# A change to a kernel

A Trainium2 kernel in Tile for eight cores. Each change is traced through the code before it is run; then its result is given, and at the end why.

## The inputs

From the reference program:

~~~python
D_MODEL = 2048
BATCH = 1
SEQ = 512
DEPTH = 1
HEAD_DIM = 64
N_HEADS_A = 16
N_HEADS_B = 16
N_KV_B = 2
REP_B = N_HEADS_B // N_KV_B
D_A = N_HEADS_A * HEAD_DIM
D_B = N_HEADS_B * HEAD_DIM
D_KV_B = N_KV_B * HEAD_DIM
D_MIX = D_A + D_B
IN_COLS = 3 * D_A + D_B + 2 * D_KV_B
N_ALIBI = N_HEADS_A + N_HEADS_B
DILATED_CFG = ((128, 1), (512, 4), (2048, 16))
SWA_WINDOW = 128
BLK = 128
D_FF = -(-(8 * D_MODEL) // (3 * 256)) * 256
EPS = 1e-6
kernel_name = "hybrid_dilated_swa_sink_alibi"
_drawn_inputs = setup_float32
def setup_float32(seed: int = 0) -> dict:
    key = jax.random.key(0)
    ks = jax.random.split(key, 12)
    f32 = jnp.float32
    x = jax.random.normal(ks[0], (BATCH, SEQ, D_MODEL), f32)
    attn_norm = 1.0 + 0.05 * jax.random.normal(ks[1], (DEPTH, D_MODEL), f32)
    w_in = jax.random.normal(ks[2], (DEPTH, D_MODEL, IN_COLS), f32) * D_MODEL ** -0.5
    sinks = 0.5 * jax.random.normal(ks[3], (DEPTH, N_HEADS_B), f32)
    out_norm_a = 1.0 + 0.05 * jax.random.normal(ks[4], (DEPTH, D_A), f32)
    out_norm_b = 1.0 + 0.05 * jax.random.normal(ks[5], (DEPTH, D_B), f32)
    w_out = jax.random.normal(ks[6], (DEPTH, D_MIX, D_MODEL), f32) * D_MIX ** -0.5
    ffn_norm = 1.0 + 0.05 * jax.random.normal(ks[7], (DEPTH, D_MODEL), f32)
    w_gate = jax.random.normal(ks[8], (DEPTH, D_MODEL, D_FF), f32) * D_MODEL ** -0.5
    w_up = jax.random.normal(ks[9], (DEPTH, D_MODEL, D_FF), f32) * D_MODEL ** -0.5
    w_down = jax.random.normal(ks[10], (DEPTH, D_FF, D_MODEL), f32) * D_FF ** -0.5
    final_norm = 1.0 + 0.05 * jax.random.normal(ks[11], (D_MODEL,), f32)
    return {"x": x, "attn_norm": attn_norm, "w_in": w_in, "sinks": sinks,
            "out_norm_a": out_norm_a, "out_norm_b": out_norm_b, "w_out": w_out,
            "ffn_norm": ffn_norm, "w_gate": w_gate, "w_up": w_up, "w_down": w_down,
            "final_norm": final_norm}
def setup_float32(seed=0):
    import zlib
    import numpy as np
    out = dict(_drawn_inputs(seed))
    spreads = {}
    factors = {}
    for name, (base, spread) in spreads.items():
        noise = np.random.default_rng([zlib.crc32(name.encode()), seed]).standard_normal(out[name].shape)
        drawn = base * np.exp(spread * noise) if base else spread * noise
        out[name] = __import__('jax').numpy.asarray(drawn.astype(out[name].dtype))
    for name, factor in factors.items():
        out[name] = (out[name] * factor).astype(out[name].dtype)
    return out
def setup_inputs():
    return {k: jnp.asarray(v).astype(jnp.bfloat16) for k, v in setup_float32(0).items()}
~~~

## The kernel

This version passes the check below. Parts that the changes do not touch are left out, as marked.

~~~python
import contextlib
import numpy as np
from concourse import mybir
import concourse.bass as bass
from concourse.masks import make_identity
ALL = ("core_a", "core_b", "hbm")
BF = mybir.dt.bfloat16
F32 = mybir.dt.float32
ACT = mybir.ActivationFunctionType
ALU = mybir.AluOpType
AX = mybir.AxisListType
ET = mybir.EngineType
EPS = 1e-6
NEG = -1e30
D = 2048
# ... lines 16 to 27 left out
def tables():
# ... lines 29 to 31 left out
    mult = ((dist <= 128).astype(np.float64) + (dist % 4 == 0) + (dist % 16 == 0)) * (dist >= 0)
    lnm = np.where(mult > 0, np.log(np.maximum(mult, 1e-9)), NEG).astype(np.float32)
# ... lines 34 to 37 left out
    return lnm, np.broadcast_to(sl[:, None, :], (8, 128, 4)).astype(np.float32).copy()
def weave(dense, light):
    n, m = len(dense), len(light)
    i = 0
    for j, f in enumerate(light):
        f()
        upto = (j + 1) * n // m
        while i < upto:
            dense[i]()
            i += 1
    while i < n:
        dense[i]()
        i += 1
def kernel(tc, ins, outs):
    nc = tc.nc
    G = [list(range(8))]
    x = ins["x"][0]
    w_in = ins["w_in"][0]
    out = outs[0][0]
    lnm_np, sl_np = tables()
    lnm_d = nc.inline_tensor(lnm_np, name="lnm")
    sl_d = nc.inline_tensor(sl_np, name="slopes")
    def after(later, earlier):
# ... lines 61 to 67 stand in the diff
        attn = attn_cm.__enter__()
        psum = st.enter_context(tc.psum_pool(name="ps", bufs=1))
        early_cm = tc.sbuf_pool(name="early", bufs=1)
        early = early_cm.__enter__()
        nbufs = {"mm": 3, "S": 2, "PT": 2, "po": 1}
        def bank(tag, shape, dt=F32):
            return psum.tile(shape, dt, tag=tag, name=tag, bufs=nbufs[tag])
        GX = pool.tile([128, 8, 1040], BF, name="GX")
        GK = pool.tile([128, 8, 192], BF, name="GK")
# ... lines 77 to 87 stand in the diff
            sem = sems.pop(0)
            inc = cc.remote_dma_broadcast_einops(dst.bitcast(F32), src.bitcast(F32), remote_sem=sem, repeat=pattern,
                                                 sizes=sizes)
# ... lines 91 to 120 stand in the diff
            nc.sync.dma_start(out=wkv[:, 8 * kc:8 * kc + 8, :], in_=wv[:, 8 * kc:8 * kc + 8, 4096:4352])
# ... lines 122 to 137 stand in the diff
                    d = nc.sync.dma_start(out=w[:, 8 * q:8 * q + 8, :],
# ... lines 139 to 144 stand in the diff
        make_identity(nc, idf[:])
        onf = pool.tile([128, 128], F32, name="onf")
        nc.vector.memset(onf[:], 1.0)
        onb = pool.tile([128, 1], BF, name="onb")
        nc.vector.memset(onb[:], 1.0)
        mhalf = pool.tile([128, 4], F32, name="mhalf")
        nc.vector.memset(mhalf[:], -0.5)
        gc = pool.tile([128, 20], F32, name="gc")
        def rstd_from(dst, src, n):
            w = int(np.prod(dst.shape[1:]))
            nc.gpsimd.tensor_scalar(out=dst, in0=src, scalar1=1.0 / n, scalar2=EPS, op0=ALU.mult, op1=ALU.add)
            nc.gpsimd.tensor_tensor(out=dst, in0=dst, in1=mhalf[:, 0:w], op=ALU.pow)
        def bc_rows(dst, rstd, n):
            ps = bank("S", [128, 128 * n])
            for t in range(n):
                dg = rot.tile([128, 128], F32, name="dg")
                nc.vector.tensor_scalar(out=dg[:], in0=idf[:], scalar1=rstd[:, t:t + 1], scalar2=None, op0=ALU.mult)
                nc.tensor.matmul(ps[:, t * 128:(t + 1) * 128], onf[:], dg[:], start=True, stop=True)
            nc.scalar.copy(out=dst, in_=ps[:])
        nc.gpsimd.iota(dist, pattern=[[-1, 512]], base=384, channel_multiplier=1,
                       allow_small_or_imprecise_dtypes=True)
# ... lines 166 to 174 stand in the diff
                                        op0=ALU.mult)
                nc.gpsimd.affine_select(out=mB[h][:], in_=mB[h][:], compare_op=ALU.is_ge, fill=NEG, base=128,
# ... lines 177 to 183 stand in the diff
        qTb, kTb = [attn.tile([128, 512], BF, name=n) for n in ("qTb", "kTb")]
        vB = attn.tile([128, 256], BF, name="vB")
        acc = {}
        def x_tr(kc, hf):
            def f():
                tp = bank("PT", [128, 4, 256], BF)
                for k in range(4):
                    for t in range(2):
                        nc.tensor.transpose(tp[:, k, t * 128:(t + 1) * 128],
                                            xs[:, 2 * hf + t, (4 * kc + k) * 128:(4 * kc + k + 1) * 128], idb[:])
# ... lines 194 to 214 stand in the diff
                    acc["qk"], acc["v"] = bank("mm", [128, 2, 256]), bank("mm", [128, 2, 128])
                qk, v = acc["qk"], acc["v"]
                for k in range(4 * kc, 4 * kc + 4):
                    r = xT[:, k, 256 * hf:256 * hf + 256]
                    nc.tensor.matmul(qk[:, 0, :], wA[0][:, k, :], r, start=k == 0, stop=k == 15, skip_group_check=True)
                    nc.tensor.matmul(qk[:, 1, :], wA[1][:, k, :], r, start=False, stop=k == 15, skip_group_check=True)
                    for t in range(2):
                        nc.tensor.matmul(v[:, t, :], xT[:, k, 256 * hf + t * 128:256 * hf + (t + 1) * 128],
                                         wA[2][:, k, :], start=(k == 0 and t == 0), stop=k == 15,
# ... lines 224 to 230 stand in the diff
                    for t in range(2):
                        nc.scalar.mul(vA[:, 256 * hf + t * 128:256 * hf + (t + 1) * 128], v[:, t, :],
                                      rstd1[:, 2 * hf + t:2 * hf + t + 1])
            return f
        wkk = early.tile([128, 16, 2, 64], BF, name="wkk")
        wvv = early.tile([128, 16, 64], BF, name="wvv")
        xTo = early.tile([128, 16, 128], BF, name="xTo")
        skv = attn.tile([128, 192], BF, name="skv")
        def kv_prep():
            gpid = nc.gpsimd.partition_id()
            grp = gpid // 4
            tl = gpid % 4
            for kc in range(2):
                ks = slice(8 * kc, 8 * kc + 8)
                for dup in range(2):
                    nc.gpsimd.tensor_copy(out=wkk[:, ks, dup, :], in_=wkv[:, ks, bass.ds(grp * 64, 64)])
                nc.gpsimd.tensor_copy(out=wvv[:, ks, :], in_=wkv[:, ks, bass.ds(grp * 64 + 128, 64)])
                nc.gpsimd.tensor_copy(out=xTo[:, ks, :], in_=xT[:, ks, bass.ds(tl * 128, 128)])
        def kv_mm():
            ps = bank("mm", [128, 192])
            for k in range(16):
                nc.tensor.matmul(ps[:, 0:128], wkk[:, k, :, :].rearrange("p a b -> p (a b)"), xTo[:, k, :],
                                 start=k == 0, stop=k == 15, skip_group_check=True)
                nc.tensor.matmul(ps[:, 128:192], xTo[:, k, :], wvv[:, k, :], start=False, stop=k == 15,
                                 skip_group_check=True)
            nc.vector.tensor_copy(out=skv[:], in_=ps[:])
            bcast(GK[:], skv[:], "R p f -> S p R f")
        def kv_take():
            grp = nc.vector.partition_id() // 4
            nc.vector.tensor_tensor(out=kTb[:].rearrange("p (t f) -> p t f", t=4), in0=GK[:, bass.ds(grp * 4, 4), 0:128],
                                    in1=r1bc[:].rearrange("p (t f) -> p t f", t=4), op=ALU.mult)
            nc.vector.tensor_tensor(out=vB[:].rearrange("p (t f) -> p t f", t=4), in0=GK[:, bass.ds(grp * 4, 4), 128:192],
                                    in1=rstd1[:].unsqueeze(2).to_broadcast([128, 4, 64]), op=ALU.mult)
        def q_b(c, hf):
            def f():
                if c == 0:
                    acc["qb"] = bank("mm", [128, 256])
                for k in range(8 * c, 8 * c + 8):
                    nc.tensor.matmul(acc["qb"][:], wA[3][:, k, :], xT[:, k, 256 * hf:256 * hf + 256], start=k == 0,
                                     stop=k == 15)
                if c == 1:
                    hs = slice(256 * hf, 256 * hf + 256)
                    nc.vector.scalar_tensor_tensor(out=qTb[:, hs], in0=acc["qb"][:], scalar=0.125, in1=r1bc[:, hs],
                                                   op0=ALU.mult, op1=ALU.mult)
            return f
        trig = {}
        def attention(is_a, hf):
            q, k, v = (qT, kT, vA) if is_a else (qTb, kTb, vB)
            go, gcol = (0, 16) if is_a else (520, 17)
            st8 = {}
            def s1(t):
                def f():
# ... lines 283 to 312 stand in the diff
                    k0, nb, nk, Ps = st8[t]
                    pt = bank("PT", [128, 2, nk], BF)
                    for h in range(2):
                        for b in range(nb):
                            nc.tensor.transpose(pt[:, h, b * 128:(b + 1) * 128], Ps[h][:, b * 128:(b + 1) * 128], idb[:])
                    pts = attn.tile([128, 2, 512], BF, name="pts", bufs=2)
                    nc.vector.tensor_copy(out=pts[:, 0, 0:nk], in_=pt[:, 0, :])
                    nc.scalar.copy(out=pts[:, 1, 0:nk], in_=pt[:, 1, :])
                    st8[t] = (k0, nb, pts)
                return f
            def s3(t):
                def f():
                    k0, nb, pts = st8[t]
                    if t % 2 == 0:
                        st8["sq"] = attn.tile([128, 256], BF, name="sq", bufs=2)
                        st8["sd"] = attn.tile([128, 2, 130], BF, name="sd", bufs=4)
                    sq, sd = st8["sq"], st8["sd"]
                    po = bank("po", [128, 128])
                    for h in range(2):
                        hp = slice(64 * h, 64 * h + 64)
                        for b in range(nb):
                            kb = k0 + b
                            vv = (v[:, kb * 128 + 64 * h:kb * 128 + 64 * h + 64] if is_a
                                  else v[:, kb * 64:kb * 64 + 64])
                            nc.tensor.matmul(po[hp, :], vv, pts[:, h, b * 128:(b + 1) * 128], start=b == 0,
                                             stop=b == nb - 1)
                    i = t % 2
                    nc.scalar.activation(out=sq[:, 128 * i:128 * i + 128], in_=po[:], func=ACT.Square)
                    nc.vector.tensor_scalar(out=sd[:, i, 0:128], in0=po[:], scalar1=gc[:, gcol:gcol + 1], scalar2=None,
                                            op0=ALU.mult)
                return f
            def s4():
                sq, sd = st8["sq"], st8["sd"]
                pq = bank("S", [128, 2])
                for i in range(2):
                    nc.tensor.matmul(pq[:, i:i + 1], sq[:, 128 * i:128 * i + 128], onb[:], start=True, stop=True)
                nc.scalar.copy(out=sd[:, :, 128:130].bitcast(F32).rearrange("p t o -> p (t o)"), in_=pq[:])
# ... lines 350 to 402 stand in the diff
            for t in (2 * hf, 2 * hf + 1):
                nc.vector.reduce_sum(out=rstd2[:, t:t + 1],
                                     in_=G2[:, :, t, 256:258].bitcast(F32).rearrange("p r o -> p (r o)"), axis=AX.X)
            ts = slice(2 * hf, 2 * hf + 2)
            rstd_from(rstd2[:, ts], rstd2[:, ts], D)
            bc_rows(r2bc[:, hf, :], rstd2[:, ts], 2)
        def up(j, hf, lp, wr):
            st8 = {}
            def rhs(k):
                return G2[:, k // 2, 2 * hf:2 * hf + 2, (k % 2) * 128:(k % 2) * 128 + 128]
            def mm(i, k0):
                def f():
                    if i == 0 and k0 == 0:
                        st8["p"] = bank("mm", [128, 2, 256] if j < 5 else [128, 1, 256])
                    w = wr if j == 5 else wgu[("w_gate", "w_up")[i], j // 2]
                    for k in range(k0, k0 + 8):
                        lw = w[:, k, :] if j == 5 else w[:, k, (j % 2) * 128:(j % 2) * 128 + 128]
                        nc.tensor.matmul(st8["p"][:, i, :].rearrange("p (t f) -> p t f", t=2), lw, rhs(k),
                                         start=k == 0, stop=k == 15)
                return f
            def fin():
                p = st8["p"]
                n = 128 if j < 5 else 64
                sl = lp.tile([128, 256], BF, name="sl")
                ac = lp.tile([128, 256], BF, name="ac", bufs=3)
                hs = slice(256 * hf, 256 * hf + 256)
# ... lines 429 to 443 left out
                else:
                    bcast(AR[:, :, hs], ac[0:64], "R (a b) f -> S (R a) b f", {"a": 16, "b": 4})
            ps = [mm(0, 0), mm(0, 8)] + ([mm(1, 0), mm(1, 8)] if j < 5 else [])
            last = ps.pop()
            return ps + [lambda: (last(), fin())]
        s3 = pool.tile([128, 4, 258], BF, name="s3")
        rf = pool.tile([128, 4], F32, name="rf")
        def down(t, lp, wd):
            pd = bank("mm", [128, 256])
            ts = slice(t * 128, (t + 1) * 128)
            for j in range(5):
                for r in range(8):
                    nc.tensor.matmul(pd[:], AC[:, j, r, ts], wd[:, j, r, :], start=(j == 0 and r == 0), stop=False)
            for b in range(4):
                nc.tensor.matmul(pd[:], AR[:, b, ts], wd[:, 5, b, :], start=False, stop=b == 3)
            x2 = lp.tile([128, 256], F32, name="x2")
            nc.vector.tensor_tensor(out=x2[:], in0=pd[:], in1=x1[:, t, :], op=ALU.add)
            junk = rot.tile([128, 1024], BF, name="junk", bufs=2)
            nc.scalar.activation(out=junk[:, 0:256], in_=x2[:], func=ACT.Square, accum_out=s3[:, t, 256:258].bitcast(F32))
            nc.vector.tensor_tensor(out=s3[:, t, 0:256], in0=x2[:], in1=gf[:], op=ALU.mult)
            bcast(GX[:, :, 258 * t:258 * t + 258], s3[:, t, :], "R p f -> S p R f")
        def finish(t, lp):
            nc.vector.reduce_sum(out=rf[:, t:t + 1],
                                 in_=GX[:, :, 258 * t + 256:258 * t + 258].bitcast(F32).rearrange("p r o -> p (r o)"),
                                 axis=AX.X)
            rstd_from(rf[:, t:t + 1], rf[:, t:t + 1], D)
            ot = lp.tile([128, 8, 256], BF, name="ot")
# ... lines 471 to 541 stand in the diff
~~~

## The check

Each version is built for the chip and then run in the instruction-level simulator with its race detector on. The run must end, and the outputs must be finite and agree with the reference within bounds. A version can fail by a data race, a semaphore race, a deadlock, NaN or inf, wrong values, a read of memory that it has not written, or a refusal by the build. The simulator fills memory that was never written with NaN and refuses most reads of bytes that still belong to an earlier tile. Tile gives a tile its slot at its first write; tiles of one tag take their slots in the order in which the code first writes them, while other ready work may be reordered; a deadlock over slots is found when the kernel is built.

## Change 1, to the kernel above

~~~diff
--- before.py
+++ after.py
@@ -61,7 +61,7 @@
         tc.add_manual_dep(later.ins, earlier.ins.name,
                           mybir.DependencyInfo(mybir.DependencyClass.Sync, mybir.DependencyReason.DATA), reason="order")
     with contextlib.ExitStack() as st:
-        st.enter_context(tc.manual_schedule(engines={ET.PE}))
+        st.enter_context(tc.manual_schedule(engines={ET.PE, ET.DVE, ET.Activation, ET.Pool, ET.SP}))
         pool = st.enter_context(tc.sbuf_pool(name="sb", bufs=1))
         rot = st.enter_context(tc.sbuf_pool(name="rot", bufs=3))
         attn_cm = tc.sbuf_pool(name="attn", bufs=1, side="right")
@@ -77,11 +77,14 @@
         G2 = pool.tile([128, 8, 4, 258], BF, name="G2")
         AC = pool.tile([128, 5, 8, 512], BF, name="AC")
         AR = pool.tile([128, 4, 512], BF, name="AR")
-        flat = AC[:].rearrange("p j r f -> p (j r f)")
-        xs = flat[:, 0:8192].rearrange("p (t d) -> p t d", t=4)
-        xT = flat[:, 8192:16384].rearrange("p (k s) -> p k s", k=16)
+        wd = pool.tile([128, 6, 8, 256], BF, name="wd")
+        wdf = wd[:].rearrange("p j r f -> p (j r f)")
+        xs = wdf[:, 0:8192].rearrange("p (t d) -> p t d", t=4)
+        wkv = wdf[:, 8192:12288].rearrange("p (k c) -> p k c", k=16)
+        xT = AC[:].rearrange("p j r f -> p (j r f)")[:, 0:8192].rearrange("p (k s) -> p k s", k=16)
+        g2f = G2[:].rearrange("p r t f -> p (r t f)")
         cc = st.enter_context(
-            tc.collective(replica_groups=G, shared_outs=[t[:] for t in (GX, GK, G2, AC, AR)], sems=23)
+            tc.collective(replica_groups=G, shared_outs=[t[:] for t in (GX, GK, G2, AC, AR)], sems=25)
         )
         sems = list(cc.sems)
         def bcast(dst, src, pattern, sizes=None):
@@ -91,30 +94,37 @@
             trig = cc.last_trigger
             cc.wait_inc(sem, inc, acquire=[dst])
             return trig
-        pid = nc.sync.partition_id()
         xv = x.rearrange("(t p) d -> p t d", p=128)
-        wA = [early.tile([128, 16, 128], BF, name=f"wA{i}") for i in range(4)]
-        wkv = flat[:, 16384:20480].rearrange("p (k c) -> p k c", k=16)
+        wA = [g2f[:, 2048 * i:2048 * i + 2048].rearrange("p (k c) -> p k c", k=16) for i in range(3)]
+        wA.append(early.tile([128, 16, 128], BF, name="wqb")[:])
         wv = w_in.rearrange("(k p) c -> p k c", p=128)
         gains = early.tile([20, 128], BF, name="gains")
         aux = AR[:].rearrange("p b f -> p (b f)").bitcast(F32)
         lnm, dist = aux[:, 0:512], aux[:, 512:1024]
         slc = pool.tile([128, 4], F32, name="slc")
         snk = pool.tile([128, 2], BF, name="snk")
-        for kc in range(4):
+        def ld_x0(kc):
             nc.sync.dma_start(out=xs[:, 0:2, kc * 512:(kc + 1) * 512], in_=xv[:, 0:2, kc * 512:(kc + 1) * 512])
-            if kc == 0:
-                nc.scalar.dma_start(out=gains[0:16, :], in_=ins["attn_norm"][0].rearrange("(k p) -> k p", p=128))
-                nc.scalar.dma_start(out=gains[16:17, :], in_=ins["out_norm_a"][:, :])
-                nc.scalar.dma_start(out=gains[17:18, :], in_=ins["out_norm_b"][:, :])
-                nc.scalar.dma_start(out=gains[18:20, :], in_=ins["ffn_norm"][0].rearrange("(k p) -> k p", p=128))
+        def ld_wa(kc):
             for i in range(3):
                 nc.sync.dma_start(out=wA[i][:, 4 * kc:4 * kc + 4, :],
                                   in_=wv[:, 4 * kc:4 * kc + 4, bass.ds(pid * 128 + 1024 * i, 128)])
-            if kc == 1:
-                nc.sync.dma_start(out=lnm, in_=lnm_d[:, :])
-                nc.sync.dma_start(out=slc[:], in_=sl_d[bass.ds(pid, 1), :, :].rearrange("o p f -> (o p) f"))
-                nc.sync.dma_start(out=snk[:], in_=ins["sinks"][:, :].to_broadcast([128, 2]))
+        ld_x0(0)
+        nc.scalar.dma_start(out=gains[0:16, :], in_=ins["attn_norm"][0].rearrange("(k p) -> k p", p=128))
+        nc.scalar.dma_start(out=gains[16:17, :], in_=ins["out_norm_a"][:, :])
+        nc.scalar.dma_start(out=gains[17:18, :], in_=ins["out_norm_b"][:, :])
+        nc.scalar.dma_start(out=gains[18:20, :], in_=ins["ffn_norm"][0].rearrange("(k p) -> k p", p=128))
+        pid = nc.sync.partition_id()
+        ld_wa(0)
+        ld_x0(1)
+        ld_wa(1)
+        ld_x0(2)
+        ld_x0(3)
+        ld_wa(2)
+        ld_wa(3)
+        nc.sync.dma_start(out=lnm, in_=lnm_d[:, :])
+        nc.sync.dma_start(out=slc[:], in_=sl_d[bass.ds(pid, 1), :, :].rearrange("o p f -> (o p) f"))
+        nc.sync.dma_start(out=snk[:], in_=ins["sinks"][:, :].to_broadcast([128, 2]))
         for kc in range(2):
             nc.sync.dma_start(out=xs[:, 2:4, kc * 1024:(kc + 1) * 1024], in_=xv[:, 2:4, kc * 1024:(kc + 1) * 1024])
         for kc in range(2):
@@ -122,16 +132,19 @@
         for kc in range(2):
             nc.sync.dma_start(out=wA[3][:, 8 * kc:8 * kc + 8, :],
                               in_=wv[:, 8 * kc:8 * kc + 8, bass.ds(pid * 128 + 3072, 128)])
+        wo = pool.tile([128, 16, 256], BF, name="wo")
         xo = pool.tile([128, 4, 256], BF, name="xo")
-        nc.sync.dma_start(out=xo[:], in_=xv[:, :, bass.ds(pid * 256, 256)])
-        wo = pool.tile([128, 16, 256], BF, name="wo")
-        nc.sync.dma_start(out=wo[:], in_=ins["w_out"][0].rearrange("(k p) c -> p k c", p=128))
         gf = pool.tile([128, 256], BF, name="gf")
-        nc.sync.dma_start(out=gf[:], in_=ins["final_norm"][:].rearrange("(o c) -> o c", o=1).to_broadcast([128, 256]))
+        def ld_wo():
+            for q in range(2):
+                nc.sync.dma_start(out=wo[:, 8 * q:8 * q + 8, :],
+                                  in_=ins["w_out"][0].rearrange("(k p) c -> p k c", p=128)[:, 8 * q:8 * q + 8, :])
+            nc.sync.dma_start(out=xo[:], in_=xv[:, :, bass.ds(pid * 256, 256)])
+            nc.sync.dma_start(out=gf[:], in_=ins["final_norm"][:].rearrange("(o c) -> o c", o=1).to_broadcast([128, 256]))
         wgu = {}
-        def load_up_block(b, p, gate=None):
+        def load_up_block(b, p, gate, names=("w_gate", "w_up")):
             lo, hi = 256 * b, min(704, 256 * b + 256)
-            for n in ("w_gate", "w_up"):
+            for n in names:
                 w = p.tile([128, 16, hi - lo], BF, name=f"{n}{b}", bufs=1)
                 wgu[n, b] = w
                 for q in range(2):
@@ -139,6 +152,8 @@
                                           in_=ins[n][0].rearrange("(k p) c -> p k c", p=128)[:, 8 * q:8 * q + 8, lo:hi])
                     if gate is not None:
                         after(d, gate)
+        warm = pool.tile([128, 512], BF, name="warm")
+        nc.vector.memset(warm[:], 0.5)
         idb = pool.tile([128, 128], BF, name="idb")
         make_identity(nc, idb[:])
         idf = pool.tile([128, 128], F32, name="idf")
@@ -166,9 +181,14 @@
         mA = [attn.tile([128, 512], F32, name=f"mA{h}") for h in range(2)]
         mB = [attn.tile([128, 256], F32, name=f"mB{h}") for h in range(2)]
         nsk = pool.tile([128, 2], F32, name="nsk")
+        LB0 = [attn.tile([128, 129], F32, name=f"LBz{h}") for h in range(2)]
+        LB = [[attn.tile([128, 257], F32, name=f"LB{h}{i}") for i in range(2)] for h in range(2)]
         def biases():
             nc.vector.tensor_scalar(out=nsk[:], in0=snk[:], scalar1=-1.0, scalar2=None, op0=ALU.mult)
             for h in range(2):
+                nc.vector.tensor_copy(out=LB0[h][:, 128:129], in_=nsk[:, h:h + 1])
+                for i in range(2):
+                    nc.vector.tensor_copy(out=LB[h][i][:, 256:257], in_=nsk[:, h:h + 1])
                 nc.vector.scalar_tensor_tensor(out=mA[h][:], in0=dist, scalar=slc[:, h:h + 1], in1=lnm,
                                                op0=ALU.mult, op1=ALU.add)
                 nc.gpsimd.tensor_scalar(out=mB[h][:], in0=dist[:, 256:512], scalar1=slc[:, 2 + h:3 + h], scalar2=None,
@@ -177,7 +197,7 @@
                                         pattern=[[-1, 256]], channel_multiplier=1)
                 nc.gpsimd.affine_select(out=mB[h][:], in_=mB[h][:], compare_op=ALU.is_ge, fill=NEG, base=-1,
                                         pattern=[[1, 256]], channel_multiplier=-1)
-        ssq = pool.tile([128, 4, 2], F32, name="ssq")
+        ssq = pool.tile([128, 4, 4], F32, name="ssq")
         rstd1 = pool.tile([128, 4], F32, name="rstd1")
         r1bc = attn.tile([128, 512], F32, name="r1bc")
         qT, kT, vA = [attn.tile([128, 512], BF, name=n) for n in ("qTa", "kTa", "vA")]
@@ -194,21 +214,24 @@
                 for k in range(4):
                     kk = 4 * kc + k
                     o = xT[:, kk, 256 * hf:256 * hf + 256]
-                    if k % 2 == 0 or hf == 1:
+                    if k < 2 or (hf == 1 and k == 2):
                         nc.vector.tensor_scalar(out=o, in0=tp[:, k, :], scalar1=gc[:, kk:kk + 1], scalar2=None,
                                                 op0=ALU.mult)
                     else:
                         nc.scalar.mul(o, tp[:, k, :], gc[:, kk:kk + 1])
-                if kc % 2 == 1:
-                    for t in range(2):
-                        junk = rot.tile([128, 1024], BF, name="junk", bufs=2)
-                        nc.scalar.activation(out=junk[:], in_=xs[:, 2 * hf + t, (kc - 1) * 512:(kc + 1) * 512],
-                                             func=ACT.Square, accum_out=ssq[:, 2 * hf + t, kc // 2:kc // 2 + 1])
-                if kc == 3:
-                    ts = slice(2 * hf, 2 * hf + 2)
-                    nc.vector.reduce_sum(out=rstd1[:, ts], in_=ssq[:, ts, :], axis=AX.X)
-                    rstd_from(rstd1[:, ts], rstd1[:, ts], D)
             return f
+        def x_sq(hf, kc, n):
+            for t in range(2):
+                junk = rot.tile([128, 1024], BF, name="junk", bufs=2)
+                nc.scalar.activation(out=junk[:, 0:512 * n], in_=xs[:, 2 * hf + t, kc * 512:(kc + n) * 512],
+                                     func=ACT.Square, accum_out=ssq[:, 2 * hf + t, kc:kc + 1])
+        def x_rstd(hf):
+            ts = slice(2 * hf, 2 * hf + 2)
+            if hf == 0:
+                nc.vector.reduce_sum(out=rstd1[:, ts], in_=ssq[:, ts, :], axis=AX.X)
+            else:
+                nc.vector.reduce_sum(out=rstd1[:, ts], in_=ssq[:, ts, 0:3:2], axis=AX.X)
+            rstd_from(rstd1[:, ts], rstd1[:, ts], D)
         def qkv_a(kc, hf):
             def f():
                 if kc == 0:
@@ -224,7 +247,6 @@
                                          skip_group_check=True)
                 if kc == 3:
                     hs = slice(256 * hf, 256 * hf + 256)
-                    bc_rows(r1bc[:, hs], rstd1[:, 2 * hf:2 * hf + 2], 2)
                     nc.vector.scalar_tensor_tensor(out=qT[:, hs], in0=qk[:, 0, :], scalar=0.125, in1=r1bc[:, hs],
                                                    op0=ALU.mult, op1=ALU.mult)
                     nc.vector.tensor_tensor(out=kT[:, hs], in0=qk[:, 1, :], in1=r1bc[:, hs], op=ALU.mult)
@@ -283,30 +305,42 @@
                     k0 = 0 if is_a else max(0, t - 1)
                     nb = t + 1 - k0
                     nk = nb * 128
-                    st8[t] = (k0, nb, nk, [])
+                    nm = rot.tile([128, 2], F32, name="nm", bufs=4)
+                    ss = rot.tile([128, 2], F32, name="ss", bufs=4)
+                    sps, Ls, Ps = [], [], []
                     for h in range(2):
                         hp = slice(64 * h, 64 * h + 64)
                         sp = bank("S", [128, 512])
                         nc.tensor.matmul(sp[:, 0:nk], q[hp, t * 128:(t + 1) * 128], k[hp, k0 * 128:k0 * 128 + nk],
                                          start=True, stop=True)
-                        L = attn.tile([128, 513], F32, name="L", bufs=4)
-                        nm = rot.tile([128, 1], F32, name="nm", bufs=8)
-                        ss = rot.tile([128, 1], F32, name="ss", bufs=8)
+                        sps.append(sp)
+                    for h in range(2):
                         if is_a:
+                            L = attn.tile([128, 512], F32, name="L", bufs=4)
                             bias, init, ne = mA[h][:, 512 - nk:512], 3e38, nk
                         else:
+                            L = LB0[h] if t == 0 else LB[h][t % 2]
                             bias, init, ne = mB[h][:, 256 - nk:256], nsk[:, h:h + 1], nk + 1
-                            nc.gpsimd.tensor_copy(out=L[:, nk:nk + 1], in_=nsk[:, h:h + 1])
-                        nc.vector.tensor_tensor_reduce(out=L[:, 0:nk], in0=sp[:, 0:nk], in1=bias, scale=-1.0,
-                                                       scalar=init, op0=ALU.add, op1=ALU.min, accum_out=nm[:])
+                        nc.vector.tensor_tensor_reduce(out=L[:, 0:nk], in0=sps[h][:, 0:nk], in1=bias, scale=-1.0,
+                                                       scalar=init, op0=ALU.add, op1=ALU.min,
+                                                       accum_out=nm[:, h:h + 1])
                         P = attn.tile([128, 513], BF, name="P", bufs=4)
-                        nc.scalar.activation(out=P[:, 0:ne], in_=L[:, 0:ne], func=ACT.Exp, bias=nm[:], scale=-1.0,
-                                             accum_out=ss[:])
-                        nc.vector.reciprocal(out=ss[:], in_=ss[:])
+                        nc.scalar.activation(out=P[:, 0:ne], in_=L[:, 0:ne], func=ACT.Exp, bias=nm[:, h:h + 1],
+                                             scale=-1.0, accum_out=ss[:, h:h + 1])
+                        Ps.append(P)
+                    st8[t] = (k0, nb, nk, Ps, ss)
+                return f
+            def s1b(t):
+                def f():
+                    k0, nb, nk, Ps, ss = st8[t]
+                    nc.vector.reciprocal(out=ss[:], in_=ss[:])
+                    Pns = []
+                    for h in range(2):
                         Pn = attn.tile([128, 512], BF, name="Pn", bufs=4)
-                        nc.vector.tensor_scalar(out=Pn[:, 0:nk], in0=P[:, 0:nk], scalar1=ss[:], scalar2=None,
-                                                op0=ALU.mult)
-                        st8[t][3].append(Pn)
+                        nc.vector.tensor_scalar(out=Pn[:, 0:nk], in0=Ps[h][:, 0:nk], scalar1=ss[:, h:h + 1],
+                                                scalar2=None, op0=ALU.mult)
+                        Pns.append(Pn)
+                    st8[t] = (k0, nb, nk, Pns)
                 return f
             def s2(t):
                 def f():
@@ -350,53 +384,57 @@
                 gw = GX[:, :, go + 260 * hf:go + 260 * hf + 260]
                 trig[is_a, hf] = bcast(gw, sd[:].rearrange("p t f -> p (t f)"), "R p f -> S p R f")
             a, b = 2 * hf, 2 * hf + 1
-            return [s1(a), s1(b), s2(a), s3(a), s2(b), s3(b), s4]
+            return [s1(a), s1b(a), s1(b), s2(a), s1b(b), s3(a), s2(b), s3(b), s4]
         x1 = pool.tile([128, 4, 256], F32, name="x1")
-        rab = pool.tile([128, 4, 2], F32, name="rab")
+        rab = pool.tile([128, 2, 4], F32, name="rab")
         def w_out(hf):
             st8 = {}
             def part(t, i):
                 def f():
-                    if i == 0:
-                        st8[t] = bank("mm", [128, 2, 256])
+                    if t % 2 == 0:
+                        st8[i] = bank("mm", [128, 2, 256])
                     for r in range(8):
                         o = 520 * i + 130 * t
-                        nc.tensor.matmul(st8[t][:, i, :], GX[:, r, o:o + 128], wo[:, 8 * i + r, :], start=r == 0,
+                        nc.tensor.matmul(st8[i][:, t % 2, :], GX[:, r, o:o + 128], wo[:, 8 * i + r, :], start=r == 0,
                                          stop=r == 7)
                 return f
+            def stats(i):
+                def f():
+                    for t in (2 * hf, 2 * hf + 1):
+                        o = 520 * i + 130 * t + 128
+                        nc.vector.reduce_sum(out=rab[:, i, t:t + 1],
+                                             in_=GX[:, :, o:o + 2].bitcast(F32).rearrange("p r o -> p (r o)"), axis=AX.X)
+                    ts = slice(2 * hf, 2 * hf + 2)
+                    rstd_from(rab[:, i, ts], rab[:, i, ts], 1024)
+                return f
+            def fin_a(t):
+                def f():
+                    nc.vector.scalar_tensor_tensor(out=x1[:, t, :], in0=st8[0][:, t % 2, :], scalar=rab[:, 0, t:t + 1],
+                                                   in1=xo[:, t, :], op0=ALU.mult, op1=ALU.add)
+                return f
             def fin(t):
                 def f():
-                    for i in range(2):
-                        o = 520 * i + 130 * t + 128
-                        nc.vector.reduce_sum(out=rab[:, t, i:i + 1],
-                                             in_=GX[:, :, o:o + 2].bitcast(F32).rearrange("p r o -> p (r o)"), axis=AX.X)
-                    rstd_from(rab[:, t, :], rab[:, t, :], 1024)
-                    if t % 2 == 0:
-                        st8["s2"] = rot.tile([128, 2, 258], BF, name="s2", bufs=2)
-                    s2 = st8["s2"]
-                    pw = st8[t]
-                    nc.vector.scalar_tensor_tensor(out=x1[:, t, :], in0=pw[:, 0, :], scalar=rab[:, t, 0:1],
-                                                   in1=xo[:, t, :], op0=ALU.mult, op1=ALU.add)
+                    s2 = rot.tile([128, 258], BF, name="s2", bufs=2)
+                    pw = st8[1][:, t % 2, :]
                     x1b = rot.tile([128, 256], BF, name="x1b", bufs=2)
-                    nc.vector.scalar_tensor_tensor(out=x1b[:], in0=pw[:, 1, :], scalar=rab[:, t, 1:2], in1=x1[:, t, :],
-                                                   op0=ALU.mult, op1=ALU.add)
-                    nc.vector.scalar_tensor_tensor(out=x1[:, t, :], in0=pw[:, 1, :], scalar=rab[:, t, 1:2],
+                    nc.vector.scalar_tensor_tensor(out=x1b[:], in0=pw, scalar=rab[:, 1, t:t + 1],
                                                    in1=x1[:, t, :], op0=ALU.mult, op1=ALU.add)
                     junk = rot.tile([128, 1024], BF, name="junk", bufs=2)
-                    nc.scalar.activation(out=junk[:, 0:256], in_=x1[:, t, :], func=ACT.Square,
-                                         accum_out=s2[:, t % 2, 256:258].bitcast(F32))
+                    nc.scalar.activation(out=junk[:, 0:256], in_=x1b[:], func=ACT.Square,
+                                         accum_out=s2[:, 256:258].bitcast(F32))
                     tp = bank("PT", [128, 256], BF)
                     for c in range(2):
                         nc.tensor.transpose(tp[:, c * 128:(c + 1) * 128], x1b[:, c * 128:(c + 1) * 128], idb[:])
-                    nc.vector.tensor_scalar(out=s2[:, t % 2, 0:128], in0=tp[:, 0:128], scalar1=gc[:, 18:19],
+                    nc.vector.tensor_scalar(out=s2[:, 0:128], in0=tp[:, 0:128], scalar1=gc[:, 18:19],
                                             scalar2=None, op0=ALU.mult)
-                    nc.scalar.mul(s2[:, t % 2, 128:256], tp[:, 128:256], gc[:, 19:20])
-                    if t % 2 == 1:
-                        gw = G2[:, :, t - 1:t + 1, :].rearrange("p r t f -> p r (t f)")
-                        trig["x1", hf] = bcast(gw, s2[:].rearrange("p t f -> p (t f)"), "R p f -> S p R f")
+                    nc.scalar.mul(s2[:, 128:256], tp[:, 128:256], gc[:, 19:20])
+                    trig["x1", t] = bcast(G2[:, :, t, :], s2[:], "R p f -> S p R f")
+                    nc.vector.scalar_tensor_tensor(out=x1[:, t, :], in0=pw, scalar=rab[:, 1, t:t + 1],
+                                                   in1=x1[:, t, :], op0=ALU.mult, op1=ALU.add)
                 return f
             a, b = 2 * hf, 2 * hf + 1
-            return [part(a, 0), part(b, 0)], [part(a, 1), part(b, 1), fin(a), fin(b)]
+            return {"A": [part(a, 0), part(b, 0)], "SA": stats(0), "FA": [fin_a(a), fin_a(b)], "SB": stats(1),
+                    "B": [part(a, 1), part(b, 1)], "F": [fin(a), fin(b)]}
         rstd2 = pool.tile([128, 4], F32, name="rstd2")
         r2bc = pool.tile([128, 2, 256], F32, name="r2bc")
         def up_stats(hf):
@@ -471,71 +509,151 @@
             nc.vector.tensor_scalar(out=ot[:], in0=GX[:, :, 258 * t:258 * t + 256], scalar1=rf[:, t:t + 1],
                                     scalar2=None, op0=ALU.mult)
             nc.sync.dma_start(out=out[t * 128:(t + 1) * 128, :], in_=ot[:].rearrange("p r c -> p (r c)"))
+        def dummy(n):
+            def f():
+                ps = bank("po", [128, 512])
+                for _ in range(n):
+                    nc.tensor.matmul(ps[:], warm[:, 0:128], warm[:], start=True, stop=True)
+            return f
+        dummy(6)()
         gps = bank("S", [128, 20], BF)
         nc.tensor.transpose(gps[:], gains[:], idb[0:20, 0:20])
         nc.vector.tensor_copy(out=gc[:], in_=gps[:])
         x_tr(0, 0)()
-        for kc in range(4):
-            if kc < 3:
-                x_tr(kc + 1, 0)()
-            qkv_a(kc, 0)()
-            if kc == 1:
-                biases()
-        dense = [x_tr(0, 1), x_tr(1, 1), qkv_a(0, 1), x_tr(2, 1), qkv_a(1, 1), x_tr(3, 1), qkv_a(2, 1), qkv_a(3, 1)]
-        weave(dense, attention(True, 0))
+        x_sq(0, 0, 1)
+        dummy(4)()
+        x_tr(1, 0)()
+        qkv_a(0, 0)()
+        x_sq(0, 1, 1)
+        dummy(4)()
+        x_tr(2, 0)()
+        qkv_a(1, 0)()
+        x_sq(0, 2, 1)
+        dummy(4)()
+        x_tr(3, 0)()
+        x_sq(0, 3, 1)
+        x_rstd(0)
+        bc_rows(r1bc[:, 0:256], rstd1[:, 0:2], 2)
+        qkv_a(2, 0)()
+        dummy(4)()
+        qkv_a(3, 0)()
+        biases()
+        A0 = attention(True, 0)
+        A0[0]()
+        x_sq(1, 0, 2)
+        x_tr(0, 1)()
+        A0[1]()
+        x_tr(1, 1)()
+        A0[2]()
+        qkv_a(0, 1)()
+        x_sq(1, 2, 2)
+        x_rstd(1)
+        A0[3]()
+        x_tr(2, 1)()
+        A0[4]()
+        qkv_a(1, 1)()
+        A0[5]()
+        A0[6]()
+        x_tr(3, 1)()
+        bc_rows(r1bc[:, 256:512], rstd1[:, 2:4], 2)
+        A0[7]()
+        qkv_a(2, 1)()
+        A0[8]()
+        load_up_block(0, pool, trig[True, 0], ("w_gate",))
         kv_prep()
+        qkv_a(3, 1)()
+        kv_mm()
+        ld_wo()
+        A1 = attention(True, 1)
+        A1[0]()
         q_b(0, 0)()
-        kv_mm()
+        A1[1]()
         q_b(1, 0)()
-        load_up_block(0, pool, trig[True, 0])
-        aA1 = attention(True, 1)
-        aB0 = attention(False, 0)
+        A1[2]()
+        q_b(0, 1)()
+        A1[3]()
+        q_b(1, 1)()
+        A1[4]()
         kv_take()
-        weave([q_b(0, 1), q_b(1, 1)], aA1[0:3] + aB0[0:2])
+        B0 = attention(False, 0)
+        A1[5]()
+        B0[0]()
+        A1[6]()
+        B0[1]()
+        B0[2]()
+        A1[7]()
+        B0[3]()
+        B0[4]()
+        A1[8]()
+        B0[5]()
+        load_up_block(0, pool, trig[True, 1], ("w_up",))
         early_cm.__exit__(None, None, None)
         late = st.enter_context(tc.sbuf_pool(name="late", bufs=1, reuse_waits="tile"))
-        for f in (aA1[3], aB0[2], aA1[4], aB0[3], aA1[5], aB0[4], aA1[6], aB0[5], aB0[6]):
-            f()
-        aB1 = attention(False, 1)
-        wa0, wb0 = w_out(0)
-        weave(wa0, aB1[0:3])
-        load_up_block(1, pool, trig[False, 0])
-        weave(wb0[0:2], aB1[3:7])
-        wb0[2]()
-        wb0[3]()
+        w0, w1 = w_out(0), w_out(1)
+        w0["SA"]()
+        B0[6]()
+        w0["A"][0]()
+        B0[7]()
+        w0["A"][1]()
+        B0[8]()
+        load_up_block(1, late, trig[False, 0])
+        B1 = attention(False, 1)
+        w0["FA"][0]()
+        w0["FA"][1]()
+        B1[0]()
+        w1["SA"]()
+        w1["A"][0]()
+        B1[1]()
+        B1[2]()
+        w1["A"][1]()
+        w1["FA"][0]()
+        w1["FA"][1]()
+        B1[3]()
+        B1[4]()
+        B1[5]()
+        w0["SB"]()
+        w0["B"][0]()
+        w0["F"][0]()
+        w0["B"][1]()
+        w0["F"][1]()
+        B1[6]()
+        B1[7]()
+        B1[8]()
         attn_cm.__exit__(None, None, None)
         lp = st.enter_context(tc.sbuf_pool(name="lp", bufs=2, side="right", reuse_waits="tile"))
-        load_up_block(2, lp, trig["x1", 0])
+        load_up_block(2, lp, trig["x1", 1])
         wr = lp.tile([128, 16, 128], BF, name="wr", bufs=1)
+        dummy(8)()
+        up_stats(0)
+        for f in up(0, 0, lp, wr):
+            f()
+        w1["SB"]()
+        for f in w1["B"]:
+            f()
+        u1 = up(1, 0, lp, wr)
+        w1["F"][0]()
+        u1[0]()
+        w1["F"][1]()
+        for f in u1[1:]:
+            f()
         nc.gpsimd.tensor_copy(out=wr[:, :, 0:64], in_=wgu["w_gate", 2][:, :, 128:192])
         nc.gpsimd.tensor_copy(out=wr[:, :, 64:128], in_=wgu["w_up", 2][:, :, 128:192])
-        wa1, wb1 = w_out(1)
-        for f in wa1:
-            f()
-        up_stats(0)
-        for f in up(0, 0, lp, wr) + wb1[0:2] + up(1, 0, lp, wr)[0:0]:
-            f()
-        u1 = up(1, 0, lp, wr)
-        u1[0]()
-        wb1[2]()
-        wb1[3]()
-        for f in u1[1:]:
-            f()
-        wd = late.tile([128, 6, 8, 256], BF, name="wd")
         wdv = ins["w_down"][0].rearrange("(r f) c -> r f c", r=8)
+        for r in range(8):
+            d = nc.sync.dma_start(out=wd[:, 0:5, r, :], in_=wdv[r, 0:640, :].rearrange("(j p) c -> p j c", p=128))
+            after(d, trig["x1", 3])
+        for r in range(8):
+            d = nc.sync.dma_start(out=wd[16 * r:16 * r + 16, 5, 0:4, :],
+                                  in_=wdv[r, 640:704, :].rearrange("(a b) c -> a b c", b=4))
         for j in range(2, 6):
             for f in up(j, 0, lp, wr):
                 f()
-        for r in range(8):
-            d = nc.sync.dma_start(out=wd[:, 0:5, r, :], in_=wdv[r, 0:640, :].rearrange("(j p) c -> p j c", p=128))
-            after(d, trig["x1", 1])
-        for r in range(8):
-            d = nc.sync.dma_start(out=wd[16 * r:16 * r + 16, 5, 0:4, :],
-                                  in_=wdv[r, 640:704, :].rearrange("(a b) c -> a b c", b=4))
         up_stats(1)
         for j in range(6):
             for f in up(j, 1, lp, wr):
                 f()
         for t in range(4):
             down(t, lp, wd)
-            finish(t, lp)
+            if t > 0:
+                finish(t - 1, lp)
+        finish(3, lp)
~~~

### Trace

1. Inventory, in the diff's order.
 - `manual_schedule` goes from PE alone to five engines.
 - A `wd` pool tile appears and `xs`, `wkv` alias it; `xT` moves to the front of AC; `wA[0..2]` alias G2; `sems` goes from 23 to 25.
 - Loads are reordered and `pid` is read later; `ld_wo` and `names=` are new.
 - `warm`, `LB0`, `LB` are new; `ssq` is [128,4,4]; `x_sq` and `x_rstd` are split out; `bc_rows` leaves `qkv_a`.
 - `s1` is split into `s1` and `s1b`. `w_out` is regrouped, with `rab` [128,2,4] and one broadcast per `t`.
 - The main sequence is rewritten and dummy matmuls are added.

2. Semaphores: does 25 match the number of `bcast` calls? Attention sends 4, kv 1, `fin` 4 (was 2), `up` 6×2 = 12, `down` 4. That makes 25; the old total was 23. `sems.pop(0)` never runs dry and no semaphore is shared.

3. Aliases in `wd`. It has 6·8·256 = 12288 elements; `xs` takes 0:8192 and `wkv` 8192:12288. The w_down DMAs write `wd[:, 0:5]` (0:10240) and `wd[..., 5, 0:4, :]` (10240:11264). The readers `x_tr`, `x_sq` and `kv_prep` are all traced earlier through the same tile, so the overlap is tracked. The second DMA loop has no `after`, but its bytes belong to `wkv`, whose Pool reads are earlier accesses of `wd`. `down` reads j = 0..4 and `5, b` for b < 4, all written.

4. `wA` in G2: 3·2048 = 6144 of 8256 elements. Can another core's x1 broadcast land while this core's `qkv_a(3, 1)` still reads weights? A remote `w0["F"][0]` needs `SB` and `B`, which read all eight ranks' B0 windows. This core's B0 window comes from `s4`, whose `pq` matmul is behind `qkv_a(3,1)` on PE. The Trainium skill's TensorE page states that matmuls start and complete in program order, so those weight reads precede the send that releases the remote write. The local side is closed by `acquire=[dst]`.

5. `xT` in AC and `lnm`/`dist` in AR. Remote AC writes come from `up(0,0)`, which needs this core's x1 for t = 0 and 1, sent after `q_b(1,1)` and after the `xTo` copy whose product `kv_mm` consumed. `dist` is consumed into `mA` on DVE and `mB` on Pool; both feed B0/A0, earlier still.

6. Names. `ld_x0(0)` does not use `pid`; `ld_wa(0)` follows its assignment. `trig[True,0]`, `trig[True,1]`, `trig[False,0]`, `trig["x1",1]` and `trig["x1",3]` are each set by a call before their use. Every `wgu` key is loaded before `up` reads it, and `wr` is copied before `up(5, 0)`.

7. `ssq`: half 0 writes columns 0..3 and sums four. Half 1 calls `x_sq(1,0,2)` and `x_sq(1,2,2)`, writing columns 0 and 2, and reads `0:3:2`, columns 0 and 2 only. No unwritten column is read. `bc_rows` for half 0 precedes `qkv_a(3, 0)`, and for half 1 precedes `qkv_a(3, 1)`, so `r1bc` is ready. `kv_take` comes after both.

8. Softmax columns. B at t = 0: nk = 128, `LB0` column 128 holds the sink, ne = 129. At t = 1, 2, 3: nk = 256, `LB[h][t%2]` column 256, ne = 257. The reduce writes only 0:nk, so the sink survives reuse. Both columns of `nm` and `ss` are written before the [128,2] reciprocal in `s1b`.

9. Slots under strict order; can a first write need a release traced later? For A1 with B0:
 - P (4): A1 takes four; `B0[0]` needs t=2's pair, freed by `A1[1]`.
 - Pn (4): `B0[1]` needs t=2's, read at `A1[3]`; `B0[4]` needs t=3's, read at `A1[6]`.
 - pts (2): `B0[3]` needs `A1[5]`; `B0[6]` needs `A1[7]`. All are earlier.
 - PSUM tags total 3+2+2+1 = 8 banks. `S` holds two `sp`, both read inside `s1`. `po` is read inside `s3`, and the dummies have no reader.
 - `mm`: `qk`, `v`, then `kv_mm` and `q_b` in turn; later `w1["B"]` and the two `up` tiles of that stretch fit three slots.

 Every release lies behind, so in-order engines have no local cycle. Each broadcast also precedes its consumers on every core.

10. `w_out` banks. `part(a,0)` and `part(b,0)` share a bank; the second `start` clears bits, not data, as the skill's PSUM page says, and the first group is closed. In `w0`, `F[0]` reads columns 0:256 while `B[1]` writes 256:512 of that bank: a collision? The Tile bank tracker orders such a pair within one tensor, and `F[0]`'s transposes stand before `B[1]` on PE, so no cycle forms. `x1b` uses the old `x1` and the in-place update runs afterwards, so the residual is added once.

11. New broadcast shape: `G2[:, :, t, :]` has 258-element rows at offset 516·t bytes, 4-byte aligned for the F32 bitcast. `s2`'s accumulator sits at byte 512. `rab[:, i, ts]` is [128,2], matching `mhalf[:, 0:2]`.

12. Space per partition, rounded to 32 B.
 - `pool`: GX 16640, GK 3072, G2 16512, AC 40960, AR 4096, wd 24576, wo 8192, xo 2048, gf 512, block 0 16384, warm 1024, idb/idf/onf 1280, x1 4096, r2bc 2048, s3 2080, small tiles 448: 143968.
 - `rot`: 1536+4096+256+1088+1024 = 8000.
 - `attn`: masks 6144, LB 5312, r1bc 2048, qkv 5632, skv 384, L 8192, P 4224, Pn 4096, pts 4096, sq 1024, sd 2176: 43328.
 - With `early` (14592): 209888. With `late` (16384): 211680.
 - The limit is about 208 KiB, so about 1,200 bytes remain. `lp`'s printed tiles, 29184, fit where `attn` was. Lines 429–443 are left out and any tile in them cannot be counted.

13. The tail. `finish(t-1)` after `down(t)` reads columns 258(t−1)..+258, while `down(t)` broadcasts the next disjoint window; `finish(3)` closes. GX's attention columns are overwritten only after every rank's AC for half 1 arrived, which follows `w1` through G2.

14. Weighing. No ordering, slot, count or shape fault appears. The riskiest new access is remote x1 data landing on `wA` in G2, closed by the PE order before `s4`'s send. The remaining doubt is the margin of about 1,200 bytes and unseen scheduling details on Pool and SP. The forecast is a pass.

Verdict before the run: it passes the check (chance of passing: 77 in 100).

### Result

The version passed the check.

## Why change 1 passed

A near version deadlocked:

~~~text
concourse.bass_interp.DeadlockException: Deadlock detected!
Tile mm_951 (needed by I-952, InstMatmult from kernel.py::398) is waiting for a slot of tag 'mm' (without tag= or offset=, a tile's tag is its name) of pool 'ps' (bufs=3); all of that tag's slots are held by mm_870, mm_886, mm_925.
If the tiles on a line above must be live at the same time, raise bufs= for their tag or give some of them another tag.
Core 0, ins I-953, InstMatmult from kernel.py::398 deadlocked waiting for instruction I-952, InstMatmult from kernel.py::398 to start in instruction I-953
[cut]
~~~

From that version to this one (the hunks that bear on the fault; one other is left out):

~~~diff
--- before.py
+++ after.py
@@ -392,9 +392,9 @@
             def part(t, i):
                 def f():
-                    if i == 0:
-                        st8[t] = bank("mm", [128, 2, 256])
+                    if t % 2 == 0:
+                        st8[i] = bank("mm", [128, 2, 256])
                     for r in range(8):
                         o = 520 * i + 130 * t
-                        nc.tensor.matmul(st8[t][:, i, :], GX[:, r, o:o + 128], wo[:, 8 * i + r, :], start=r == 0,
+                        nc.tensor.matmul(st8[i][:, t % 2, :], GX[:, r, o:o + 128], wo[:, 8 * i + r, :], start=r == 0,
                                          stop=r == 7)
                 return f
@@ -410,5 +410,5 @@
             def fin_a(t):
                 def f():
-                    nc.vector.scalar_tensor_tensor(out=x1[:, t, :], in0=st8[t][:, 0, :], scalar=rab[:, 0, t:t + 1],
+                    nc.vector.scalar_tensor_tensor(out=x1[:, t, :], in0=st8[0][:, t % 2, :], scalar=rab[:, 0, t:t + 1],
                                                    in1=xo[:, t, :], op0=ALU.mult, op1=ALU.add)
                 return f
@@ -416,7 +416,7 @@
                 def f():
                     s2 = rot.tile([128, 258], BF, name="s2", bufs=2)
-                    pw = st8[t]
+                    pw = st8[1][:, t % 2, :]
                     x1b = rot.tile([128, 256], BF, name="x1b", bufs=2)
-                    nc.vector.scalar_tensor_tensor(out=x1b[:], in0=pw[:, 1, :], scalar=rab[:, 1, t:t + 1],
+                    nc.vector.scalar_tensor_tensor(out=x1b[:], in0=pw, scalar=rab[:, 1, t:t + 1],
                                                    in1=x1[:, t, :], op0=ALU.mult, op1=ALU.add)
                     junk = rot.tile([128, 1024], BF, name="junk", bufs=2)
@@ -607,4 +607,6 @@
         B1[2]()
         w1["A"][1]()
+        w1["FA"][0]()
+        w1["FA"][1]()
         B1[3]()
         B1[4]()
@@ -622,6 +624,4 @@
         load_up_block(2, lp, trig["x1", 1])
         wr = lp.tile([128, 16, 128], BF, name="wr", bufs=1)
-        w1["FA"][0]()
-        w1["FA"][1]()
         dummy(8)()
         up_stats(0)
~~~

The place most open to failure is the `mm` tag, with three slots, while `w0` and `w1` overlap on the in-order PE queue. Here `if t % 2 == 0: st8[i] = bank("mm", [128, 2, 256])` gives one tile per branch `i` for both rows. `w0["A"]` opens one tile, and `w0["FA"]` reads it for the last time before `w1["A"]` opens the next. `w1["FA"]` ends that one before `w0["B"]` opens its own. In issue order no two of these tiles are live at the same time.

The near version opened `st8[t]` at `i == 0` and kept it until `fin(t)` had read `pw[:, 1, :]`. So t = 0, 1, 2 filled the three slots, and `w1["A"][1]` asked for a fourth, the tile of t = 3. The first release needed `w0["B"][0]`, which is later on PE. The message fits: line 398, counted from the hunk header, is the matmul in `part`, and `mm_951` waits, by code order the tile of t = 3, with `mm_870`, `mm_886` and `mm_925` held, and I-953 waits behind I-952 on the same printed matmul. The rule comes from the message: a tile needs a free slot of its tag. By count the regrouping alone suffices, and the earlier `w1["FA"]` only shortens a hold (not run).

On a chip. No chip run of this version is shown, and a pass in the simulator leaves that open.

The trace in hindsight. The forecast was right. Step 9 came nearest to the deciding account: its claim "Every release lies behind" holds. Its `mm` list, however, goes from `q_b` to `w1["B"]` and leaves out the tiles of `w0["A"]`, `w1["A"]` and `w0["B"]`, the stretch where the near version stuck; step 10 looked at those banks for accumulate bits and collisions, not for slots. Recounted, the 25 broadcasts, the P, Pn and pts releases, and the byte sums 209888 and 211680 hold. Step 13 gives one false reason: `down(0)` and `down(1)` read `AC[:, j, r, ts]` in the columns of half 0, so their broadcasts into GX do not need every rank's AC for half 1. Its conclusion holds all the same, because `down(0)` stands behind the half-1 `up` matmuls on PE, and those read every rank's x1 for t = 2 and 3 from G2, which each rank sends only after `w1` has read GX. Step 12 rested partly on left-out lines, any tiles in which were uncounted; the result settles that space doubt, and the doubt about Pool and SP scheduling, for the build and simulator.

To carry over. When two stages that accumulate in PSUM are interleaved on an in-order PE queue, list for each tile of the tag its first write and its last read in issue order, and check that the count live at each new first write stays below `bufs`.
